# A change to a kernel

A Trainium2 kernel in raw Bass. Each change is traced through the code before it is run; then its result is given, and at the end why.

## The inputs

From the reference program:

~~~python
D_MODEL = 1024
BATCH = 1
SEQ = 1024
DEPTH = 1
GRID_W = 64
CTX_LEN = 256
A_HEADS = 4
A_DQK = 128
A_DV = 256
A_QK_WIDTH = A_HEADS * A_DQK
A_WIDTH = A_HEADS * A_DV
MLSTM_CHUNK = 128
SHORT_CONV_W = 5
B_GROUPS = 4
B_WIDTH = 1024
B_CHUNK = 128
ROWS_PER_CHUNK = B_CHUNK // GRID_W
D_FF = -(-(8 * D_MODEL) // (3 * 256)) * 256
N_MOD = 6
EPS = 1e-6
IN_SIZES = (A_QK_WIDTH, A_QK_WIDTH, A_WIDTH, A_WIDTH, 4 * A_HEADS, B_WIDTH, B_WIDTH, D_MODEL, D_MODEL)
IN_WIDTH = sum(IN_SIZES)
IN_SPLITS = tuple(int(s) for s in np.cumsum(IN_SIZES)[:-1])
kernel_name = 'hybrid_mlstm_gmlp_diffusion_block'
_drawn_inputs = setup_inputs
def setup_inputs(seed: int = 0) -> dict:
    key = jax.random.key(seed)
    ks = jax.random.split(key, 24)
    L, D = DEPTH, D_MODEL
    def nrm(k, shape, scale):
        return jax.random.normal(k, shape, jnp.float32) * scale
    gate_i = nrm(ks[11], (L, 2, A_HEADS), 0.1)
    gate_f = jnp.linspace(3.0, 6.0, A_HEADS, dtype=jnp.float32) + nrm(ks[12], (L, 2, A_HEADS), 0.1)
    gate_b = jnp.stack([gate_i, gate_f], axis=2).reshape(L, 4 * A_HEADS)
    return {
        'x': nrm(ks[0], (BATCH, SEQ, D), 1.0),
        'c': nrm(ks[1], (BATCH, D), 1.0),
        'ctx': nrm(ks[2], (BATCH, CTX_LEN, D), 1.0),
        'c_ctx': nrm(ks[3], (D,), 1.0),
        'w_ada': nrm(ks[4], (L, D, N_MOD * D), 0.5 * D ** -0.5),
        'b_ada': nrm(ks[5], (L, N_MOD * D), 0.02),
        'norm1_g': 1.0 + nrm(ks[6], (L, D), 0.1),
        'norm2_g': 1.0 + nrm(ks[7], (L, D), 0.1),
        'w_in': nrm(ks[8], (L, D, IN_WIDTH), D ** -0.5),
        'conv_w': nrm(ks[9], (L, SHORT_CONV_W, 2 * A_QK_WIDTH), SHORT_CONV_W ** -0.5),
        'conv_b': nrm(ks[10], (L, 2 * A_QK_WIDTH), 0.02),
        'gate_b': gate_b,
        'head_g': 1.0 + nrm(ks[13], (L, A_HEADS, A_DV), 0.1),
        'vnorm_g': 1.0 + nrm(ks[14], (L, B_WIDTH), 0.1),
        'w_spatial': nrm(ks[15], (L, B_GROUPS, B_CHUNK, B_CHUNK), 0.5 * B_CHUNK ** -0.5),
        'b_spatial': 1.0 + nrm(ks[16], (L, B_GROUPS, B_CHUNK), 0.1),
        'w_pa': nrm(ks[17], (L, A_WIDTH, D), A_WIDTH ** -0.5),
        'w_pb': nrm(ks[18], (L, B_WIDTH, D), B_WIDTH ** -0.5),
        'w_out': nrm(ks[19], (L, D, D), D ** -0.5),
        'w_ff1': nrm(ks[20], (L, D, D_FF), D ** -0.5),
        'w_ff3': nrm(ks[21], (L, D, D_FF), D ** -0.5),
        'w_ff2': nrm(ks[22], (L, D_FF, D), D_FF ** -0.5),
        'final_g': 1.0 + nrm(ks[23], (D,), 0.1),
    }
def setup_inputs(seed=0):
    import zlib
    import numpy as np
    out = dict(_drawn_inputs(seed))
    spreads = {}
    factors = {'ctx': 6.6,
     'c_ctx': 3.809,
     'b_ada': 2.676,
     'norm1_g': 3.007,
     'conv_b': 64.0,
     'head_g': 5.695,
     'vnorm_g': 8.0,
     'b_spatial': 4.552,
     'norm2_g': 4.788}
    for name, (base, spread) in spreads.items():
        noise = np.random.default_rng([zlib.crc32(name.encode()), seed]).standard_normal(out[name].shape)
        drawn = base * np.exp(spread * noise) if base else spread * noise
        out[name] = __import__('jax').numpy.asarray(drawn.astype(out[name].dtype))
    for name, factor in factors.items():
        out[name] = (out[name] * factor).astype(out[name].dtype)
    return out
~~~

## The kernel

This version passes the check below. Parts that the changes do not touch are left out, as marked.

~~~python
from contextlib import ExitStack
import concourse.bass as bass
from concourse import mybir
F32 = mybir.dt.float32
F32R = mybir.dt.float32r
I32 = mybir.dt.int32
ALU = mybir.AluOpType
ACT = mybir.ActivationFunctionType
AX = mybir.AxisListType.X
ds = bass.ds
P = 128
D = 1024
KT = D // P
NLAT, NCTX = 1024, 256
LT, CT = NLAT // P, NCTX // P
TT = LT + CT
HALF = 512
HEADS, DQK, DV = 4, 128, 256
L = 128
DFF = 2816
CW = 256
# ... lines 22 to 27 stand in the diff
DVA = DV + 2
QSCALE = 0.25 * DQK ** -0.5
N_H, N_V, N_U, N_PB, N_PA, N_O, N_F = 0, 12, 16, 20, 28, 36, 40
T_H, T_V, T_U, T_PB, T_PA, T_O, T_X, T_F = 0, 40, 56, 64, 80, 96, 112, 120
HT = 10
FT = 12
A, B, C = 0, 1, 2
LINKS_H, LINKS_U, LINKS_O = 76, 4, 8
MAGIC = float(0x5F3759DF)
def tile_of(direction, j):
    if direction == 0:
        return j
    return CT - 1 - j if j < CT else TT + CT - 1 - j
class Chain:
    def __init__(self, eng, semaphore):
        self.eng, self.sem, self.base, self.i, self.per, self.n = eng, semaphore, 0, 0, 0, 0
    def link(self, instruction):
        self.n += 1
        instruction.then_inc(self.sem, 1)
        self.eng.wait_ge(self.sem, self.i * self.per + (self.base + self.n))
    def enter(self, i, per):
        self.base, self.n, self.i, self.per = self.base + self.n, 0, i, per
    def leave(self, passes):
        assert self.n == self.per, (self.n, self.per)
        self.base, self.n, self.i, self.per = self.base + passes * self.per, 0, 0, 0
def build(nc, x, c, ctx, c_ctx, w_ada, b_ada, norm1_g, norm2_g, w_in, conv_w, conv_b, gate_b, head_g,
# ... lines 54 to 57 left out
    ada_v, win_v = rows_first(w_ada), rows_first(w_in)
# ... lines 59 to 62 left out
    with es:
        def sb(name, shape, dt=F32, stack=es):
            return stack.enter_context(nc.sbuf_tensor(name, shape, dt))
        def sem(name):
# ... lines 67 to 72 stand in the diff
        mod = sb("mod", [P, 6, KT])
# ... lines 74 to 82 stand in the diff
            ada_raw = [sb(f"ada_raw{k}", [P, 2 * D], stack=tmp) for k in range(4)]
        whi = [sb(f"whi{k}", [P, 8 * CW], F32R) for k in range(2)]
        wlo = [sb(f"wlo{k}", [P, 8 * CW], F32R) for k in range(2)]
        with ExitStack() as sH:
            ctx_hi = sb("ctx_hi", [P, KT, NCTX], F32R, sH)
            ctx_lo = sb("ctx_lo", [P, KT, NCTX], F32R, sH)
# ... lines 89 to 97 stand in the diff
                nM = sb("nM", [8, NLAT], stack=s1)
                nMr = sb("nMr", [8, NLAT], stack=s1)
                hc = sb("hc", [P, 5, 2, TT], stack=s1)
# ... lines 101 to 108 left out
                WB = sb("WB", [P, 2, NLAT], stack=s1)
                ktok = sb("ktok", [P, TT, DQK], stack=s1)
                vaug = sb("vaug", [P, TT, DVA], stack=s1)
# ... lines 112 to 125 stand in the diff
                    mpv = sb("mpv", [8, TT + 1], stack=s2)
                    dg8 = sb("dg8", [8, 2, 8, TT], stack=s2)
                    zer = sb("zer", [8, L], stack=s2)
                    ones8 = sb("ones8", [8, P], stack=s2)
# ... lines 130 to 172 left out
        PD = [es.enter_context(nc.psum_tensor(f"PD{s}", [P, 2 * HALF], F32)) for s in range(2)]
        PM = es.enter_context(nc.psum_tensor("PM", [P, 4 * HALF], F32))
        consts = sem("consts")
        vec_in = sem("vec_in")
        gate_in = sem("gate_in")
# ... lines 178 to 183 left out
        slot_free = [sem(f"slot_free{s}") for s in range(2)]
        dve_own = sem("dve_own")
        act_own = sem("act_own")
        pool_own = sem("pool_own")
        vecT = sem("vecT")
# ... lines 189 to 194 stand in the diff
        ada_mm = sem("ada_mm")
        adarow_ready = sem("adarow_ready")
        adacol_done = sem("adacol_done")
# ... lines 198 to 210 stand in the diff
        g5_ready = sem("g5_ready")
        head_cols = sem("head_cols")
        conv_done = sem("conv_done")
# ... lines 214 to 245 left out
        sv_done = sem("sv_done")
        y_f32 = sem("y_f32")
        y_hi_d = sem("y_hi_d")
        yb_ready = sem("yb_ready")
# ... lines 250 to 252 left out
        sg_used = sem("sg_used")
# ... lines 254 to 270 left out
        def _(sp):
            for t in range(TT):
                src = ctx_t[:, t, :] if t < CT else x_t[:, t - CT, :]
# ... lines 274 to 278 left out
            def load(n, *sources):
                for half in range(2):
                    for view, col, width in sources:
                        sp.lower_ap_dma(view[:, 4 * half:4 * half + 4, ds(col, width)])
                    sp.wait_ge(w_ready[half], n + 1)
                    at = 0
                    for view, col, width in sources:
                        dst = raw[half][:, :].rearrange("p (k n) -> p k n", k=4)[:, :, at:at + width]
                        sp.dma_start(dst, view[:, 4 * half:4 * half + 4, ds(col, width)])\
                            .then_inc(raw_in[half], 16)
                        at += width
            def load_rows(n, block_no):
                for half in range(2):
                    sp.lower_ap_dma(f2_v[:, ds(block_no * 2 + half, 1), :])
                    sp.wait_ge(w_ready[half], n + 1)
                    dst = raw[half][:, :].rearrange("p (o n) -> p o n", o=1)
                    sp.dma_start(dst, f2_v[:, ds(block_no * 2 + half, 1), :]).then_inc(raw_in[half], 16)
# ... lines 296 to 304 left out
            load_qk(0)
            with sp.Fori(0, HEADS - 1) as h:
                load_vo(h)
# ... lines 308 to 314 stand in the diff
            with sp.Fori(0, 4) as i:
                load(i + N_U, (win_v, i * CW + CU, CW))
            with sp.Fori(0, 4) as i:
                load(i * 2 + N_PB, (win_v, i * CW + CGB, CW))
# ... lines 319 to 331 left out
            last = NFB - 2
# ... lines 333 to 340 left out
        def _(pool):
            own = Chain(pool, pool_own)
            own.link(nc.gpsimd.memset(ident[:, :], 0.0))
# ... lines 344 to 363 stand in the diff
                                        base=0, pattern=[[sign, L]], channel_multiplier=-sign)\
                    .then_inc(consts, 1)
            for pad in (slice(0, PAD), slice(PAD + NLAT, 2 * PAD + NLAT)):
                nc.gpsimd.memset(work[:, :, pad], 0.0).then_inc(consts, 1)
            for pad in (slice(0, PAD), slice(PAD + NCTX, 2 * PAD + NCTX)):
                nc.gpsimd.memset(kcraw[:, pad], 0.0).then_inc(consts, 1)
            nc.gpsimd.memset(vaug[:, :, DV:DVA], 1.0).then_inc(consts, 1)
# ... lines 371 to 381 left out
            pool.wait_ge(spill, 16 * HEADS + 1)
# ... lines 383 to 400 left out
            pool.dma_start(fg[:, :], final_g.rearrange("(o n) -> o n", o=1).to_broadcast([P, D]))\
                .then_inc(fg_in, 16)
# ... lines 403 to 408 stand in the diff
            act.dma_start(rows1[80:88, :], conv_b.rearrange("o (k p) -> (o k) p", p=P)).then_inc(vec_in, 16)
            act.dma_start(rows1[88:128, :], conv_w.rearrange("o m (k p) -> (o m k) p", p=P)).then_inc(vec_in, 16)
            act.dma_start(rows2[0:8, :], head_g.rearrange("o h (k p) -> (o h k) p", p=P)).then_inc(vec_in, 16)
            act.dma_start(rows2[8:16, :], vnorm_g.rearrange("o (k p) -> (o k) p", p=P)).then_inc(vec_in, 16)
            def split_hi(raw_at, buf, free=None):
                if free is not None:
                    act.wait_ge(tile_done, free)
                for half in range(2):
                    act.wait_ge(raw_in[half], raw_at)
# ... lines 418 to 426 stand in the diff
                                              accum_out=rs[:, 0, t:t + 1]))
            for t in range(0, TT, 2):
                act.wait_ge(xT_done, t + 1)
# ... lines 430 to 457 stand in the diff
                act.wait_ge(tile_done, T + 2)
                nc.scalar.activation(work[:, 1, PAD:PAD + NLAT], PD[1][:, :], ACT.Copy).then_inc(slot_free[1], 1)
                act.wait_ge(tile_done, T + 3)
                nc.scalar.activation(kcraw[:, PAD:PAD + NCTX], PD[0][:, 0:NCTX], ACT.Copy)\
                    .then_inc(slot_free[0], 1)
                act.wait_ge(conv_done, h * 3 + 1)
                nc.scalar.activation(WB[:, 0, :], qT[:, :], ACT.Tanh, scale=0.5).then_inc(th_done, 1)
                def v_out(n):
                    s = (3 + n) % 2
                    act.wait_ge(tile_done, T + (4 + n))
                    nc.scalar.activation(vaug[:, 2 * n:2 * n + 2, 0:DV],
                                         PD[s][:, :].rearrange("p (t n) -> p t n", t=2)[:, :, 0:DV],
                                         ACT.Copy).then_inc(slot_free[s], 1)
                act.wait_ge(conv_done, h * 3 + 2)
                nc.scalar.activation(WB[:, 1, :], kT[:, NCTX:], ACT.Tanh, scale=0.5).then_inc(th_done, 1)
                v_out(0)
                act.wait_ge(conv_done, h * 3 + 3)
                nc.scalar.activation(junkH[:, :], kT[:, 0:NCTX], ACT.Tanh, scale=0.5).then_inc(th_done, 1)
# ... lines 476 to 479 left out
                for d in range(2):
                    act.wait_ge(nm_ready, h * 2 + (d + 1))
                    for t in range(LT):
                        at = d * NLAT + t * L
                        i = nc.scalar.activation(WB[:, d, t * L:(t + 1) * L], PM[:, at:at + L], ACT.Exp,
                                                 bias=hc[:, 3, d, CT + t:CT + t + 1])
# ... lines 486 to 489 left out
                for d in range(2):
                    for t in range(LT):
                        at = PAD + t * L
                        i = nc.scalar.activation(work[:, d, at:at + L], work[:, d, at:at + L], ACT.Exp,
                                                 bias=hc[:, 0, d, CT + t:CT + t + 1])
                i.then_inc(d_ready, 1)
                for m in range(2):
                    act.wait_ge(spill, h * 16 + 1)
                    act.wait_ge(tile_done, T + (9 + m))
                    nc.scalar.activation(sgo[:, m, :], PD[m][:, :], ACT.Tanh, scale=0.5).then_inc(slot_free[m], 1)
# ... lines 500 to 512 stand in the diff
                    if cc == 0:
                        split_next(i * 2 + (N_V + 1), B, i * 8 + T_V)
                    else:
                        split_next(i * 2 + (N_V + 2), A, i * 8 + (T_V + 4))
                    for p in range(4):
                        act.wait_ge(tile_done, i * 8 + (T_V + 4 * cc + p + 1))
# ... lines 519 to 526 left out
            nc.scalar.activation(wsp_hi[:, :, :], PM[:, HALF:2 * HALF].rearrange("p (g t) -> p g t", g=4),
                                 ACT.Copy).then_inc(wsp_hi_d, 1)
# ... lines 529 to 613 left out
            for t in range(LT):
                act.wait_ge(slot_free[t % 2], (T_F + 4 + FT * (NFB - 1) + t) // 2 + 2)
                own.link(nc.scalar.activation(junkF[:, :], xs[:, t, :], ACT.Square, accum_out=rs[:, 0, t:t + 1]))
        @block.vector
# ... lines 618 to 625 stand in the diff
                for _ in range(3):
                    own.link(v.tensor_tensor(t, y, y, ALU.mult))
                    own.link(v.tensor_tensor(t, t, a, ALU.mult))
                    own.link(v.tensor_scalar(t, t, -0.5, 1.5, ALU.mult, ALU.add))
                    own.link(v.tensor_tensor(y, y, t, ALU.mult))
            def split_lo(n, buf):
                for half in range(2):
                    at = slice(half * 4 * CW, (half + 1) * 4 * CW)
                    dve.wait_ge(hi_done, n * 2 + (half + 1))
                    v.tensor_tensor(wlo[buf][:, at], raw[half][:, :], whi[buf][:, at].bitcast(F32),
                                    ALU.subtract).then_inc(w_ready[half], 1)
            dve.wait_ge(vecT, 1)
            own.link(v.tensor_copy(cols2[:, :], PM[:, P:P + 16]))
            v.tensor_copy(cols[:, :], PM[:, 0:P]).then_inc(cols_ready, 1)
            dve.wait_ge(cth_ready, 1)
            dve.wait_ge(cols_ready, 1)
            flat = csil[:, :, :].rearrange("p s k -> p (s k)")
# ... lines 643 to 653 stand in the diff
                    .then_inc(xT_read[1], 1)
            dve.wait_ge(ada_mm, KT)
            v.tensor_copy(xtok[0:2, 0:2, :].rearrange("p a b -> p (a b)"), PM[0:2, :]).then_inc(adarow_ready, 1)
            dve.wait_ge(adacol_done, 1)
# ... lines 658 to 708 stand in the diff
                at = slice(j * L, (j + 1) * L)
                own.link(v.tensor_tensor_scan(mrow[:, at], urow[:, at], urow[:, at], mpv[:, j:j + 1],
                                              ALU.max, ALU.max))
                end = slice((j + 1) * L - 1, (j + 1) * L)
# ... lines 713 to 722 left out
            v.tensor_copy(mrow[:, NCTX:], brow[:, TT * P - 1:NCTX - 1:-1]).then_inc(row_ready, 1)
# ... lines 724 to 726 left out
            for k, g in ((0, 4), (1, 3)):
                on_all = PM[:, 160 + 80 * k:240 + 80 * k].rearrange("p (r j) -> p r j", j=TT)
                v.tensor_copy(G5[:, g, 0:4, :], on_all[:, 0:4, :])
                v.tensor_copy(G5[:, g, 4:8, 0:CT], on_all[:, 4:8, CT - 1::-1])
                i = v.tensor_copy(G5[:, g, 4:8, CT:], on_all[:, 4:8, TT - 1:CT - 1:-1])
                i.then_inc(pm_free, 1)
            dve.wait_ge(pm_free, 2)
# ... lines 734 to 740 stand in the diff
                              G5[:, :, :, :].rearrange("p g (d h) t -> p g d (h t)", d=2)[:, :, :, ds(h * TT, TT)])
                taps = cols[:, 80:128].rearrange("p (m t) -> p m t", t=8)
                v.tensor_copy(cwh[:, 0, :].unsqueeze(2), taps[:, :, ds(h, 1)])
                v.tensor_copy(cwh[:, 1, :].unsqueeze(2), taps[:, :, ds(h + HEADS, 1)])
                v.tensor_scalar(hgh[:, :], cols2[:, ds(h * 2, 2)], 0.5, None, ALU.mult)
                for d in range(2):
# ... lines 747 to 753 stand in the diff
                    for m in range(1, TAPS):
                        i = v.scalar_tensor_tensor(out=dst, in0=src[:, m:m + width],
                                                   scalar=cwh[:, which, m + 1:m + 2], in1=dst,
                                                   op0=ALU.mult, op1=ALU.add)
# ... lines 758 to 774 left out
                v.scalar_tensor_tensor(out=kT[:, 0:NCTX], in0=junkH[:, :], scalar=1.0, in1=kT[:, 0:NCTX],
                                       op0=ALU.add, op1=ALU.mult).then_inc(qk_ready, 1)
# ... lines 777 to 788 left out
                dve.wait_ge(s_done, h + 1)
                dve.wait_ge(d_ready, h + 1)
# ... lines 791 to 796 stand in the diff
                            continue
                        bank = PM[:, (2 + d) * HALF:(2 + d) * HALF + DVA - 1]
# ... lines 799 to 801 left out
                        else:
                            dve.wait_ge(c_ready, h * 18 + (2 * j + d - 1))
                            t = tile_of(d, j)
                            v.scalar_tensor_tensor(out=Cst[:, d, (j + 1) % 2, 0:DVA - 1],
                                                   in0=Cst[:, d, j % 2, 0:DVA - 1], scalar=hc[:, 4, d, t:t + 1],
                                                   in1=bank, op0=ALU.mult, op1=ALU.add).then_inc(c_ready, 1)
                    if j < CT:
                        continue
                    for d in range(2):
# ... lines 811 to 813 left out
                        dve.wait_ge(num_done, h * 16 + (2 * (j - CT) + d + 1))
# ... lines 815 to 818 left out
                        first = (j - CT < LT // 2)
# ... lines 820 to 826 left out
                dve.wait_ge(act_own, h * LT + (TT + 1 + LT))
# ... lines 828 to 832 left out
                for m in range(2):
                    dve.wait_ge(sgo_ready, h * 2 + (m + 1))
# ... lines 835 to 841 stand in the diff
                    q = i * 2 + cc
                    for k in range(KT):
# ... lines 844 to 847 left out
                        else:
                            dve.wait_ge(ada2_used, q * KT + (k + 2))
                            v.scalar_tensor_tensor(out=Tacc[:, :], in0=ada2[k % 2][:, :],
                                                   scalar=csil[:, 0, k:k + 1], in1=Tacc[:, :],
                                                   op0=ALU.mult, op1=ALU.add).then_inc(ada2_used, 1)
                    dve.wait_ge(T_mm, q + 1)
                    v.tensor_tensor(mod[:, ds(q + 2, 1), :], PM[:, 0:KT].rearrange("p (o k) -> p o k", o=1),
                                    cols[:, ds(q * KT + 48, KT)].unsqueeze(1), ALU.add).then_inc(mod_ready, 1)
# ... lines 856 to 858 left out
            dve.wait_ge(act_own, TT + 1 + HEADS * LT + LT)
# ... lines 860 to 891 left out
            with dve.Fori(0, 4) as i:
                for m in range(2):
                    split_lo(i * 2 + (N_PB + 1 + m), B if m == 0 else A)
                for m in range(2):
                    at = Mb[:, ds(i * 2 + m, 1), :]
# ... lines 897 to 905 left out
            with dve.Fori(0, 4) as i:
                for m in range(2):
                    split_lo(i * 2 + (N_PA + 1 + m), B if m == 0 else A)
                    at = Mb[:, ds(i * 2 + m, 1), :]
# ... lines 910 to 1004 left out
        def _(pe):
            mm = nc.tensor.matmul
# ... lines 1007 to 1014 left out
            def channels(s, n, buf, m, hi, lo, tile_wait=None):
                w = [q[buf][:, :].rearrange("p (k n) -> p k n", k=KT)[:, :, m * P:(m + 1) * P]
                     for q in (whi, wlo)]
                width = NCTX if hi is ctx_hi else HALF
                for k in range(KT):
                    if k % 4 == 0:
                        ready(n, k // 4)
                    if tile_wait is not None:
                        tile_wait(k)
                    for step, (wk, src) in enumerate(((w[0], hi), (w[0], lo), (w[1], hi))):
                        for e, part in enumerate(halves(src, k)):
                            i = mm(PD[s][:, e * HALF:e * HALF + width], wk[:, k, :], part,
                                   start=(k == 0 and step == 0), stop=(k == KT - 1 and step == 2))
                i.then_inc(tile_done, 1)
            def tokens(s, n, buf, hi, lo, tiles, wait=None):
                w = [q[buf][:, :].rearrange("p (k n) -> p k n", k=KT) for q in (whi, wlo)]
                for e, t in enumerate(tiles):
                    at = slice(t * P, (t + 1) * P)
# ... lines 1033 to 1044 left out
            nc.tensor.transpose(PM[:, P:P + 16], rows2[:, :], ident[0:16, 0:16]).then_inc(vecT, 1)
            for t in range(TT):
                pe.wait_ge(xn_ready, t + 1)
                if t >= 2:
                    pe.wait_ge(xT_read[t % 2], t // 2)
# ... lines 1050 to 1054 left out
            for k in range(KT):
# ... lines 1056 to 1059 left out
                i.then_inc(ada_mm, 1)
            pe.wait_ge(adarow_ready, 1)
            for j in range(2 * KT):
# ... lines 1063 to 1091 stand in the diff
                        at = 80 * kind + 8 * t + 4 * d
                        mm(PM[:, at:at + 4], rows[0:8, t * P:(t + 1) * P], ident[0:8, 4 * d:4 * d + 4],
# ... lines 1094 to 1106 stand in the diff
                pe.wait_ge(pm_free, h * 2 + 2)
                for d, rows in ((0, nM), (1, nMr)):
                    for e in range(2):
                        at = d * NLAT + e * HALF
# ... lines 1111 to 1113 left out
                free(3)
                tokens(1, n + 1, B, ctx_hi, ctx_lo, (0, 1))
# ... lines 1116 to 1124 stand in the diff
                for t in range(TT):
# ... lines 1126 to 1136 stand in the diff
                    pe.wait_ge(slot_free[s], h * 5 + 5)
                for j in range(TT):
# ... lines 1139 to 1151 left out
                    for d in range(2):
# ... lines 1153 to 1155 left out
                        pe.wait_ge(c_ready, h * 18 + (2 * j + d - 1))
                        if j > CT:
                            pe.wait_ge(h_written, h * 16 + (2 * (j - CT) + d - 1))
# ... lines 1159 to 1170 stand in the diff
            with pe.Fori(0, 2) as i:
                for cc in range(2):
                    for p in range(4):
                        pe.wait_ge(slot_free[p % 2], i * 4 + (T_V // 2 + 2 * cc + p // 2 + 1))
# ... lines 1175 to 1178 left out
                    for k in range(KT):
                        last = mm(PM[:, k:k + 1], Tacc[:, k * P:(k + 1) * P], one1[:, :], start=True, stop=True)
                    last.then_inc(T_mm, 1)
# ... lines 1182 to 1185 left out
            with pe.Fori(0, 2) as i:
                for jj in range(4):
# ... lines 1188 to 1194 left out
                    for c8 in range(LT):
                        dst = PM[:, b * NLAT + c8 * P:b * NLAT + (c8 + 1) * P].unsqueeze(1)
                        for step, (src, wk) in enumerate(((vn_hi[b], wsp_hi), (vn_hi[b], wsp_lo),
                                                          (vn_lo[b], wsp_hi))):
                            last = mm(dst, src[:, c8, :], wk[:, g, :], start=(step == 0), stop=(step == 2))
# ... lines 1200 to 1216 left out
            def broadcast_gate(count):
                pe.wait_ge(diag_ready, count)
                pe.wait_ge(ones_ready, 1)
                for e in range(2):
                    last = mm(PM[:, e * HALF:(e + 1) * HALF], onesP[:, :], diag[:, 4 * e:4 * e + 4, :],
# ... lines 1222 to 1233 left out
            for k in range(KT):
                free(T_X + k)
                for t in range(LT):
                    last = nc.tensor.transpose(PD[k % 2][:, t * P:(t + 1) * P], xn[:, t, k * P:(k + 1) * P],
                                               ident[:, :])
                last.then_inc(tile_done, 1)
            def down(T, n):
                w = [q[C][:, :].rearrange("p (k n) -> p k n", k=2) for q in (whi, wlo)]
                for t in range(LT):
                    pe.wait_ge(slot_free[t % 2], T[t])
                    at = slice(t * P, (t + 1) * P)
                    for k in range(2):
                        if t == 0:
                            ready(n, k)
                        for step, (src, wk) in enumerate(((f_hi, w[0]), (f_hi, w[1]), (f_lo, w[0]))):
                            for e in range(2):
                                last = mm(PD[t % 2][:, e * HALF:(e + 1) * HALF], src[:, k, at],
# ... lines 1251 to 1290 left out
~~~

## The check

Each version is built for the chip and then run in the instruction-level simulator with its race detector on. The run must end, and the outputs must be finite and agree with the reference within bounds. A version can fail by a data race, a semaphore race, a deadlock, NaN or inf, wrong values, a read of memory that it has not written, or a refusal by the build. The simulator fills memory that was never written with NaN and refuses most reads of bytes that still belong to an earlier tile.

## Change 1, to the kernel above

~~~diff
--- before.py
+++ after.py
@@ -22,6 +22,7 @@
 NFB = DFF // CW
 EPS = 1e-6
 TAPS = 5
+GM = 40
 PAD = TAPS // 2
 CQ, CK, CV, CO, CG, CU, CVB, CGA, CGB = 0, 512, 1024, 2048, 3072, 3088, 4112, 5136, 6160
 NEG = -1.0e30
@@ -67,6 +68,7 @@
             return es.enter_context(nc.semaphore(name))
         ident = sb("ident", [P, P])
         one1 = sb("one1", [P, 1])
+        gb8 = sb("gb8", [8, 2])
         cols = sb("cols", [P, P])
         cols2 = sb("cols2", [P, 16])
         csil = sb("csil", [P, 2, KT])
@@ -74,9 +76,14 @@
         b1 = sb("b1", [P, 2, 2 * KT])
         a1 = sb("a1", [P, 2, KT])
         a2 = sb("a2", [P, KT])
-        note = sb("note", [P, 12])
+        note = sb("note", [P, 16])
         rs = sb("rs", [P, 4, 16])
         R_hi = sb("R_hi", [P, KT, NLAT], F32R)
+        with ExitStack() as tmp:
+            rows1 = sb("rows1", [P, P], stack=tmp)
+            rows2 = sb("rows2", [16, P], stack=tmp)
+            wg = sb("wg", [P, KT, 16], stack=tmp)
+            wgz = sb("wgz", [P, KT, 2, GM], stack=tmp)
         R_lo = sb("R_lo", [P, KT, NLAT], F32R)
         raw = [sb(f"raw{k}", [P, 4 * CW]) for k in range(2)]
         with ExitStack() as tmp:
@@ -89,9 +96,9 @@
             with ExitStack() as s0:
                 xtok = sb("xtok", [P, TT, D], stack=s0)
                 xnT = sb("xnT", [P, KT, TT * P], stack=s0)
-                rows1 = sb("rows1", [P, P], stack=s0)
-                rows2 = sb("rows2", [16, P], stack=s0)
                 cth = sb("cth", [P, 2 * KT], stack=s0)
+                wg_hi = sb("wg_hi", [P, KT, 2, GM], F32R, s0)
+                wg_lo = sb("wg_lo", [P, KT, 2, GM], F32R, s0)
             with ExitStack() as s1:
                 mask = sb("mask", [P, 2, L], stack=s1)
                 G5 = sb("G5", [P, 5, 8, TT], stack=s1)
@@ -112,14 +119,8 @@
                 Cst = sb("Cst", [P, 2, 2, DVA], stack=s1)
                 junkH = sb("junkH", [P, DV], stack=s1)
                 with ExitStack() as s2:
-                    jrev = sb("jrev", [P, P], stack=s2)
-                    wg = sb("wg", [P, KT, 16], stack=s2)
-                    wg_hi = sb("wg_hi", [P, KT, 16], F32R, s2)
-                    wg_lo = sb("wg_lo", [P, KT, 16], F32R, s2)
-                    gbb = sb("gbb", [P, 16], stack=s2)
-                    gt = sb("gt", [P, TT, 2, 2, HEADS], stack=s2)
-                    gw = sb("gw", [P, 2, TT, 2 * HEADS], stack=s2)
-                    Gp = sb("Gp", [P, 2, 2, TT, 8], stack=s2)
+                    frow = sb("frow", [8, TT * P], stack=s2)
+                    lrow = sb("lrow", [8, TT * P], stack=s2)
                     urow = sb("urow", [8, TT * P], stack=s2)
                     brow = sb("brow", [8, TT * P], stack=s2)
                     mrow = sb("mrow", [8, TT * P], stack=s2)
@@ -189,6 +190,7 @@
         cols_ready = sem("cols_ready")
         cth_ready = sem("cth_ready")
         csil_ready = sem("csil_ready")
+        mod1_ready = sem("mod1_ready")
         xn_ready = sem("xn_ready")
         xT_done = sem("xT_done")
         xT_read = [sem(f"xT_read{s}") for s in range(2)]
@@ -198,13 +200,13 @@
         h_ready = sem("h_ready")
         h_hi = sem("h_hi")
         h_lo = sem("h_lo")
+        wgz_ready = sem("wgz_ready")
         wg_hi_done = sem("wg_hi_done")
+        f_copied = sem("f_copied")
         wg_ready = sem("wg_ready")
         gates_mm = sem("gates_mm")
         sig_arg = sem("sig_arg")
         sig_ln = sem("sig_ln")
-        gp_ready = sem("gp_ready")
-        grow_done = sem("grow_done")
         row_ready = sem("row_ready")
         gcol_done = sem("gcol_done")
         exp_arg = sem("exp_arg")
@@ -308,7 +310,7 @@
                 load_qk(h + 1)
                 spill_ya(h)
             load_vo(HEADS - 1)
-            load(N_V, (win_v, CVB, CW))
+            load(N_V, (win_v, CVB, DQK), (win_v, CVB + DQK, DQK))
             spill_ya(HEADS - 1)
             with sp.Fori(1, 4) as i:
                 load(i + N_V, (win_v, i * CW + CVB, CW))
@@ -344,20 +346,19 @@
             nc.gpsimd.affine_select(out=ident[:, :], in_=ident[:, :], compare_op=ALU.not_equal, fill=1.0,
                                     base=0, pattern=[[-1, P]], channel_multiplier=1).then_inc(consts, 1)
             nc.gpsimd.memset(one1[:, :], 1.0).then_inc(consts, 1)
+            nc.gpsimd.memset(wgz[:, :, :, :], 0.0).then_inc(consts, 1)
             credits = 0
             for s, count in ((w_ready[0], 1), (w_ready[1], 1), (spill, 1), (ada2_used, 2), (mod_ready, 1),
-                             (sv_done, 2), (yb_ready, 2), (sg_used, 1)):
+                             (sv_done, 2), (yb_ready, 2), (sg_used, 1),
+                             (slot_free[0], 1), (slot_free[1], 1)):
                 for _ in range(count):
                     nc.gpsimd.memset(note[:, credits:credits + 1], 0.0).then_inc(s, 1)
                     credits += 1
             pool.wait_ge(h_lo, 2 * KT)
-            own.link(nc.gpsimd.memset(jrev[:, :], 0.0))
-            nc.gpsimd.affine_select(out=jrev[:, :], in_=jrev[:, :], compare_op=ALU.not_equal, fill=1.0,
-                                    base=1 - P, pattern=[[1, P]], channel_multiplier=1).then_inc(consts, 1)
+            pool.wait_ge(gates_mm, 1)
             nc.gpsimd.memset(zer[:, :], 0.0).then_inc(consts, 1)
             nc.gpsimd.memset(ones8[:, :], 1.0).then_inc(consts, 1)
             nc.gpsimd.memset(mpv[:, :], 0.0).then_inc(consts, 1)
-            nc.gpsimd.memset(Gp[:, :, :, :, :], 0.0).then_inc(consts, 1)
             own.link(nc.gpsimd.memset(mask[:, :, :], 0.0))
             for d, sign in ((0, 1), (1, -1)):
                 nc.gpsimd.affine_select(out=mask[:, d, :], in_=mask[:, d, :], compare_op=ALU.is_ge, fill=NEG,
@@ -403,6 +404,12 @@
         @block.scalar
         def _(act):
             own = Chain(act, act_own)
+            act.dma_start(wg[:, :, :], win_v[:, :, CG:CG + 16]).then_inc(gate_in, 16)
+            for d in range(2):
+                for kind in range(2):
+                    at = 8 * d + 4 * kind
+                    act.dma_start(gb8[4 * d:4 * d + 4, kind:kind + 1],
+                                  gate_b[:, at:at + 4].rearrange("o (h e) -> (o h) e", e=1)).then_inc(gate_in, 16)
             for at, v in ((0, c), (8, c_ctx.rearrange("(o n) -> o n", o=1)), (16, norm1_g), (24, norm2_g)):
                 act.dma_start(rows1[at:at + KT, :], v.rearrange("o (k p) -> (o k) p", p=P)).then_inc(vec_in, 16)
             act.dma_start(rows1[32:80, :], b_ada.rearrange("o (k p) -> (o k) p", p=P)).then_inc(vec_in, 16)
@@ -418,9 +425,11 @@
                     nc.scalar.activation(whi[buf][:, half * 4 * CW:(half + 1) * 4 * CW], raw[half][:, :],
                                          ACT.Copy).then_inc(hi_done, 1)
             def split_next(n, buf, free):
-                split_hi(n * 16 + 80, buf, free)
+                split_hi(n * 16 + 96, buf, free)
             act.wait_ge(cols_ready, 1)
             nc.scalar.activation(cth[:, :], cols[:, 0:2 * KT], ACT.Tanh, scale=0.5).then_inc(cth_ready, 1)
+            act.wait_ge(wgz_ready, 4)
+            nc.scalar.activation(wg_hi[:, :, :, :], wgz[:, :, :, :], ACT.Copy).then_inc(wg_hi_done, 1)
             for t in range(TT):
                 act.wait_ge(x_in[t], 16)
                 own.link(nc.scalar.activation(xnT[:, 0, 0:D], xtok[:, t, :], ACT.Square,
@@ -430,28 +439,28 @@
                 nc.scalar.activation(xnT[:, :, t * P:(t + 1) * P],
                                      PD[0][:, :].rearrange("p (k t) -> p k t", k=KT), ACT.Copy)\
                     .then_inc(xT_read[0], 1)
-            for n in range(2 * KT):
-                k = n % KT
-                act.wait_ge(h_ready, n + 1)
-                dst, src = (R_hi[:, k, :], xnT[:, k, NCTX:]) if n < KT else (ctx_hi[:, k, :], xnT[:, k, 0:NCTX])
-                nc.scalar.activation(dst, src, ACT.Copy).then_inc(h_hi, 1)
-            act.wait_ge(h_lo, 2 * KT)
-            act.dma_start(wg[:, :, :], win_v[:, :, CG:CG + 16]).then_inc(gate_in, 16)
-            act.dma_start(gbb[:, :], gate_b.to_broadcast([P, 16])).then_inc(gate_in, 16)
-            act.wait_ge(gate_in, 32)
-            nc.scalar.activation(wg_hi[:, :, :], wg[:, :, :], ACT.Copy).then_inc(wg_hi_done, 1)
+            act.wait_ge(mod1_ready, 1)
+            act.wait_ge(xT_read[1], TT // 2)
+            act.wait_ge(xT_read[0], TT // 2)
+            for k in range(KT):
+                for s, dst, src in ((0, R_hi, xnT[:, k, NCTX:]), (1, ctx_hi, xnT[:, k, 0:NCTX])):
+                    nc.scalar.activation(dst[:, k, :], src, ACT.Identity, scale=a1[:, s, k:k + 1],
+                                         bias=b1[:, s, k:k + 1]).then_inc(h_hi, 1)
+            act.wait_ge(ada_mm, KT)
+            split_hi(32, A)
+            act.wait_ge(gates_mm, 1)
+            for (at, width), src in (((0, NCTX), PM[32:GM, NLAT:NLAT + NCTX]), ((NCTX, NLAT), PM[32:GM, 0:NLAT])):
+                nc.scalar.activation(frow[:, at:at + width], src, ACT.Copy).then_inc(f_copied, 1)
             act.wait_ge(sig_arg, 1)
-            own.link(nc.scalar.activation(gw[:, 1, :, :], gw[:, 0, :, :], ACT.Exp, scale=-1.0))
-            nc.scalar.activation(gw[:, 1, :, :], gw[:, 1, :, :], ACT.Ln, bias=1.0).then_inc(sig_ln, 1)
+            own.link(nc.scalar.activation(lrow[:, :], lrow[:, :], ACT.Exp, scale=-1.0))
+            nc.scalar.activation(lrow[:, :], lrow[:, :], ACT.Ln, bias=1.0).then_inc(sig_ln, 1)
             act.wait_ge(exp_arg, 1)
             nc.scalar.activation(G5[:, 1, :, :], G5[:, 1, :, :], ACT.Exp).then_inc(g5_ready, 1)
             nc.scalar.activation(G5[:, 2, :, :], G5[:, 2, :, :], ACT.Exp, scale=-1.0).then_inc(g5_ready, 1)
             nc.scalar.activation(G5[:, 4, :, :], G5[:, 4, :, :], ACT.Exp).then_inc(g5_ready, 1)
-            act.wait_ge(consts, 14)
+            act.wait_ge(consts, 13)
             with act.Fori(0, HEADS) as h:
                 T = h * HT + T_H
-                act.wait_ge(slot_free[1], h * 5 + 1)
-                split_hi(h * 64 + 32, A)
                 act.wait_ge(tile_done, T + 1)
                 nc.scalar.activation(work[:, 0, PAD:PAD + NLAT], PD[0][:, :], ACT.Copy).then_inc(slot_free[0], 1)
                 split_hi(h * 64 + 48, B)
@@ -500,13 +509,13 @@
                     act.wait_ge(slot_free[m], h * 5 + 6)
                     nc.scalar.activation(sgo[:, m, :], sgo[:, m, :], ACT.Identity, scale=hgh[:, m:m + 1],
                                          bias=hgh[:, m:m + 1]).then_inc(sgo_ready, 1)
+                split_hi(h * 64 + 96, A)
                 own.enter(h, LT)
                 for n, t in enumerate((4, 3, 5, 2, 6, 1, 7, 0)):
                     act.wait_ge(h_written, h * 16 + (10 + n // 2 * 2))
                     own.link(nc.scalar.activation(junkH[:, :], Hh[:, t, :], ACT.Square,
                                                   accum_out=rs[:, 0, t:t + 1]))
                 own.leave(HEADS)
-            split_next(N_V, A, T_V)
             act.wait_ge(pm_free, 10)
             with act.Fori(0, 2) as i:
                 for cc in range(2):
@@ -618,8 +627,8 @@
         def _(dve):
             own = Chain(dve, dve_own)
             v = nc.vector
-            def rsqrt(n, count):
-                s, a, y, t = (rs[:, k, 0:n] for k in range(4))
+            def rsqrt(n, count, first=0):
+                s, a, y, t = (rs[:, k, first:n] for k in range(4))
                 own.link(v.tensor_scalar(a, s, 1.0 / count, EPS, ALU.mult, ALU.add))
                 own.link(v.tensor_scalar(t.bitcast(I32), a.bitcast(I32), 1, None, ALU.logical_shift_right))
                 own.link(v.tensor_scalar(y.bitcast(I32), t.bitcast(I32), -1.0, MAGIC, ALU.mult, ALU.add))
@@ -643,11 +652,22 @@
             own.link(v.scalar_tensor_tensor(out=flat, in0=cth[:, :], scalar=1.0, in1=cols[:, 0:2 * KT],
                                             op0=ALU.add, op1=ALU.mult))
             v.tensor_scalar(flat, flat, 0.5, None, ALU.mult).then_inc(csil_ready, 1)
-            dve.wait_ge(act_own, TT)
-            rsqrt(TT, D)
-            for t in range(TT):
-                v.tensor_scalar(xtok[:, t, :], xtok[:, t, :], rs[:, 2, t:t + 1], None, ALU.mult)\
-                    .then_inc(xn_ready, 1)
+            dve.wait_ge(gate_in, 16 * 5)
+            dve.wait_ge(consts, 3)
+            for kind in range(2):
+                for d in range(2):
+                    at = 32 * kind + 4 * d
+                    i = v.tensor_copy(wgz[:, :, d, at:at + 4], wg[:, :, 8 * d + 4 * kind:8 * d + 4 * kind + 4])
+                    i.then_inc(wgz_ready, 1)
+            for first, end in ((0, 4), (4, 7), (7, TT)):
+                dve.wait_ge(act_own, end)
+                rsqrt(end, D, first)
+                for t in range(first, end):
+                    v.tensor_scalar(xtok[:, t, :], xtok[:, t, :], rs[:, 2, t:t + 1], None, ALU.mult)\
+                        .then_inc(xn_ready, 1)
+            dve.wait_ge(wg_hi_done, 1)
+            v.tensor_tensor(wg_lo[:, :, :, :], wgz[:, :, :, :], wg_hi[:, :, :, :].bitcast(F32), ALU.subtract)\
+                .then_inc(wg_ready, 1)
             for t in range(1, TT, 2):
                 dve.wait_ge(xT_done, t + 1)
                 v.tensor_copy(xnT[:, :, t * P:(t + 1) * P], PD[1][:, :].rearrange("p (k t) -> p k t", k=KT))\
@@ -658,51 +678,45 @@
             own.link(v.tensor_tensor(b1[:, :, :], PM[:, 0:4 * KT].rearrange("p (j s) -> p s j", s=2),
                                      cols[:, 32:48].unsqueeze(1).to_broadcast([P, 2, 2 * KT]), ALU.add))
             for s in range(2):
-                own.link(v.scalar_tensor_tensor(out=a1[:, s, :], in0=b1[:, s, KT:2 * KT], scalar=1.0,
-                                                in1=cols[:, 16:24], op0=ALU.add, op1=ALU.mult))
+                i = v.scalar_tensor_tensor(out=a1[:, s, :], in0=b1[:, s, KT:2 * KT], scalar=1.0,
+                                           in1=cols[:, 16:24], op0=ALU.add, op1=ALU.mult)
+                if s == 0:
+                    own.link(i)
+            i.then_inc(mod1_ready, 1)
+            dve.wait_ge(mod1_ready, 1)
             dve.wait_ge(xT_read[0], TT // 2)
             dve.wait_ge(xT_read[1], TT // 2)
+            h32 = xtok[:, :, :].rearrange("p t n -> p (t n)")
             for n in range(2 * KT + 1):
                 if n < 2 * KT:
-                    k, s = n % KT, n // KT
-                    span = xnT[:, k, NCTX:] if s == 0 else xnT[:, k, 0:NCTX]
-                    v.tensor_scalar(span, span, a1[:, s, k:k + 1], b1[:, s, k:k + 1], ALU.mult, ALU.add)\
-                        .then_inc(h_ready, 1)
+                    k, s = n // 2, n % 2
+                    src = xnT[:, k, NCTX:] if s == 0 else xnT[:, k, 0:NCTX]
+                    at = k * TT * P + (0 if s == 0 else NLAT)
+                    v.tensor_scalar(h32[:, at:at + (NLAT if s == 0 else NCTX)], src, a1[:, s, k:k + 1],
+                                    b1[:, s, k:k + 1], ALU.mult, ALU.add).then_inc(h_ready, 1)
                 if n >= 1:
-                    k, s = (n - 1) % KT, (n - 1) // KT
+                    k, s = (n - 1) // 2, (n - 1) % 2
+                    at = k * TT * P + (0 if s == 0 else NLAT)
                     dve.wait_ge(h_hi, n)
-                    if s == 0:
-                        v.tensor_tensor(R_lo[:, k, :], xnT[:, k, NCTX:], R_hi[:, k, :].bitcast(F32),
-                                        ALU.subtract).then_inc(h_lo, 1)
-                    else:
-                        v.tensor_tensor(ctx_lo[:, k, :], xnT[:, k, 0:NCTX], ctx_hi[:, k, :].bitcast(F32),
-                                        ALU.subtract).then_inc(h_lo, 1)
-            dve.wait_ge(wg_hi_done, 1)
-            v.tensor_tensor(wg_lo[:, :, :], wg[:, :, :], wg_hi[:, :, :].bitcast(F32), ALU.subtract)\
-                .then_inc(wg_ready, 1)
+                    dve.wait_ge(h_ready, n)
+                    hi, lo = ((R_hi, R_lo), (ctx_hi, ctx_lo))[s]
+                    v.tensor_tensor(lo[:, k, :], h32[:, at:at + (NLAT if s == 0 else NCTX)],
+                                    hi[:, k, :].bitcast(F32), ALU.subtract).then_inc(h_lo, 1)
+            split_lo(N_H, A)
             dve.wait_ge(gates_mm, 1)
-            own.link(v.tensor_tensor(gt[:, :, :, :, :].rearrange("p t d k h -> p t (d k h)"),
-                                     PM[:, 0:16 * TT].rearrange("p (t g) -> p t g", g=16),
-                                     gbb[:, :].unsqueeze(1).to_broadcast([P, TT, 16]), ALU.add))
-            f_gates = gt[:, :, :, 1, :]
-            shape4 = [P, TT, 2, HEADS]
-            fw = [gw[:, k, :, :].rearrange("p t (d h) -> p t d h", d=2) for k in range(2)]
-            own.link(v.tensor_scalar(fw[0], f_gates, -1.0, None, ALU.mult))
-            v.tensor_tensor(fw[0], fw[0], f_gates, ALU.max).then_inc(sig_arg, 1)
-            dve.wait_ge(consts, 7)
-            for d in range(2):
-                v.tensor_copy(Gp[:, 0, d, :, 4 * d:4 * d + 4], gt[:, :, d, 0, :]).then_inc(gp_ready, 1)
+            own.link(v.tensor_scalar(urow[:, 0:NCTX], PM[0:8, NLAT:NLAT + NCTX], gb8[:, 0:1], None, ALU.add))
+            own.link(v.tensor_scalar(urow[:, NCTX:], PM[0:8, 0:NLAT], gb8[:, 0:1], None, ALU.add))
+            dve.wait_ge(f_copied, 2)
+            own.link(v.tensor_scalar(frow[:, :], frow[:, :], gb8[:, 1:2], None, ALU.add))
+            v.scalar_tensor_tensor(out=lrow[:, :], in0=frow[:, :], scalar=-1.0, in1=frow[:, :],
+                                   op0=ALU.mult, op1=ALU.max).then_inc(sig_arg, 1)
             dve.wait_ge(sig_ln, 1)
-            for d in range(2):
-                own.link(v.tensor_scalar(fw[0][:, :, d, :], f_gates[:, :, d, :], 0.0, None, ALU.min))
-                v.tensor_tensor(Gp[:, 1, d, :, 4 * d:4 * d + 4], fw[0][:, :, d, :], fw[1][:, :, d, :],
-                                ALU.subtract).then_inc(gp_ready, 1)
-            dve.wait_ge(grow_done, 1)
-            v.tensor_copy(urow[:, 0:D], PD[0][0:8, :]).then_inc(slot_free[0], 1)
-            v.tensor_copy(urow[:, D:], PD[1][0:8, 0:NCTX]).then_inc(slot_free[1], 1)
+            own.link(v.scalar_tensor_tensor(out=frow[:, :], in0=frow[:, :], scalar=0.0, in1=lrow[:, :],
+                                            op0=ALU.min, op1=ALU.subtract))
+            dve.wait_ge(consts, 6)
             for j in range(TT):
                 at = slice(j * L, (j + 1) * L)
-                i = v.tensor_tensor_scan(brow[:, at], PM[0:8, at], zer[:, :], 0.0, ALU.add, ALU.add)
+                i = v.tensor_tensor_scan(brow[:, at], frow[:, at], zer[:, :], 0.0, ALU.add, ALU.add)
             own.link(i)
             own.link(v.tensor_tensor(urow[:, :], urow[:, :], brow[:, :], ALU.subtract))
             for j in range(TT):
@@ -734,7 +748,7 @@
             own.link(v.tensor_tensor(G5[:, 1, :, :], G5[:, 0, :, :], G5[:, 4, :, :], ALU.subtract))
             v.tensor_tensor(G5[:, 4, :, :], G5[:, 3, :, :], G5[:, 4, :, :], ALU.subtract).then_inc(exp_arg, 1)
             dve.wait_ge(g5_ready, 3)
-            dve.wait_ge(consts, 14)
+            dve.wait_ge(consts, 13)
             with dve.Fori(0, HEADS) as h:
                 own.enter(h, LINKS_H)
                 v.tensor_copy(hc[:, :, :, :],
@@ -747,7 +761,6 @@
                     i = v.tensor_copy(selm[:, d, :], ident[0:8, ds(h + HEADS * d, 1)].to_broadcast([8, P]))
                 i.then_inc(head_cols, 1)
                 dve.wait_ge(head_cols, h + 1)
-                split_lo(h * 3 + N_H, A)
                 def conv(dst, src, which, width):
                     own.link(v.tensor_scalar(dst, src[:, 0:width], cwh[:, which, 1:2], cwh[:, which, 0:1],
                                              ALU.mult, ALU.add))
@@ -791,6 +804,7 @@
                 for d in range(2):
                     v.tensor_tensor(work[:, d, PAD:PAD + NLAT], PM[:, 0:NLAT], work[:, d, PAD:PAD + NLAT],
                                     ALU.mult).then_inc(sw_ready, 1)
+                split_lo(h * 3 + (N_H + 3), A)
                 for j in range(TT):
                     for d in range(2):
                         if j == TT - 1:
@@ -835,7 +849,6 @@
                     v.tensor_tensor(sgo[:, m, :], PM[:, m * NLAT:(m + 1) * NLAT], sgo[:, m, :], ALU.mult)\
                         .then_inc(pm_free, 1)
                 own.leave(HEADS)
-            split_lo(N_V, A)
             with dve.Fori(0, 2) as i:
                 for cc in range(2):
                     split_lo(i * 2 + (N_V + 1 + cc), B if cc == 0 else A)
@@ -1063,29 +1076,25 @@
                 i = mm(PM[:, 2 * j:2 * j + 2], xtok[0:2, j // KT, (j % KT) * P:(j % KT + 1) * P], ident[0:2, 0:2],
                        start=True, stop=True)
             i.then_inc(adacol_done, 1)
-            pe.wait_ge(h_lo, 2 * KT)
             pe.wait_ge(wg_ready, 1)
-            for t in range(TT):
-                hi, lo = (ctx_hi, ctx_lo) if t < CT else (R_hi, R_lo)
-                at = slice(t * P, (t + 1) * P) if t < CT else slice((t - CT) * P, (t - CT + 1) * P)
-                for k in range(KT):
-                    for step, (src, wk) in enumerate(((hi, wg_hi), (hi, wg_lo), (lo, wg_hi))):
-                        i = mm(PM[:, 16 * t:16 * t + 16], src[:, k, at], wk[:, k, :],
-                               start=(k == 0 and step == 0), stop=(k == KT - 1 and step == 2))
+            for k in range(KT):
+                pe.wait_ge(h_lo, 2 * k + 2)
+                for d in range(2):
+                    for step, (wk, src, csrc) in enumerate(((wg_hi, R_hi, ctx_hi), (wg_hi, R_lo, ctx_lo),
+                                                            (wg_lo, R_hi, ctx_hi))):
+                        if d == 0:
+                            parts = (src[:, k, 0:HALF], src[:, k, HALF:], csrc[:, k, :])
+                        else:
+                            parts = (src[:, k, NLAT - 1:HALF - 1:-1], src[:, k, HALF - 1::-1], csrc[:, k, ::-1])
+                        for at, part in zip((0, HALF, NLAT), parts):
+                            i = mm(PM[0:GM, at:at + (HALF if at < NLAT else NCTX)], wk[:, k, d, :], part,
+                                   start=(k == 0 and step == 0 and d == 0),
+                                   stop=(k == KT - 1 and step == 2 and d == 1))
             i.then_inc(gates_mm, 1)
-            pe.wait_ge(consts, 3)
-            for kind in range(2):
-                pe.wait_ge(gp_ready, 2 * kind + 2)
-                for j in range(TT):
-                    if kind == 1:
-                        dst = PM[0:8, j * L:(j + 1) * L]
-                    else:
-                        dst = PD[j // KT][0:8, (j % KT) * L:(j % KT + 1) * L]
-                    for d, order in ((0, ident), (1, jrev)):
-                        i = mm(dst, Gp[:, kind, d, tile_of(d, j), :], order[:, :], start=(d == 0), stop=(d == 1))
-            i.then_inc(grow_done, 1)
+            for m in range(2):
+                pe.wait_ge(slot_free[m], 1)
+                channels(m, N_H, A, m, R_hi, R_lo)
             pe.wait_ge(row_ready, 1)
-            pe.wait_ge(consts, 5)
             for kind, (fwd, bwd) in enumerate(((urow, revr), (brow, mrow))):
                 for t in range(TT):
                     for d, rows in ((0, fwd), (1, bwd)):
@@ -1094,13 +1103,10 @@
                            start=True, stop=True)
             mm(PM[:, 160:320], ones8[:, :], dg8[:, :, :, :].rearrange("p k r j -> p (k r j)"),
                start=True, stop=True).then_inc(gcol_done, 1)
-            with pe.Fori(0, HEADS) as h:
+            def head(h, last):
                 def free(c):
                     pe.wait_ge(slot_free[c % 2], h * 5 + (c // 2 + 1))
                 n = h * 3 + N_H
-                for m in range(2):
-                    free(m)
-                    channels(m, n, A, m, R_hi, R_lo)
                 free(2)
                 channels(0, n, A, 1, ctx_hi, ctx_lo)
                 pe.wait_ge(head_cols, h + 1)
@@ -1116,9 +1122,6 @@
                 for p in range(4):
                     free(4 + p)
                     tokens(p % 2, n + 1, B, R_hi, R_lo, (2 * p, 2 * p + 1))
-                for m in range(2):
-                    free(8 + m)
-                    channels(m, n + 2, A, m, R_hi, R_lo)
                 pe.wait_ge(qk_ready, h * 2 + 2)
                 pe.wait_ge(nm_ready, h * 2 + 2)
                 pe.wait_ge(wb_ready, h + 1)
@@ -1126,11 +1129,15 @@
                     at = t * P if t < CT else NLAT + (t - CT) * P
                     i = nc.tensor.transpose(PM[:, at:at + P], kT[:, t * P:(t + 1) * P], ident[:, :])
                 i.then_inc(ktr_done, 1)
+                free(8)
+                channels(0, n + 2, A, 0, R_hi, R_lo)
                 pe.wait_ge(ktok_ready, h * 2 + 1)
                 for t in range(LT):
                     i = mm(PM[:, t * L:(t + 1) * L], kT[:, NCTX + t * L:NCTX + (t + 1) * L],
                            qT[:, t * L:(t + 1) * L], start=True, stop=True)
                 i.then_inc(s_done, 1)
+                free(9)
+                channels(1, n + 2, A, 1, R_hi, R_lo)
                 pe.wait_ge(ktok_ready, h * 2 + 2)
                 pe.wait_ge(kw_ready, h * 2 + 2)
                 for s in range(2):
@@ -1159,12 +1166,19 @@
                         mm(bank, work[:, d, PAD + lat:PAD + lat + L], vaug[:, t, 0:DVA - 1], start=True, stop=False)
                         mm(bank, WB[:, d, lat:lat + L], Cst[:, d, j % 2, 0:DVA - 1], start=False, stop=True)\
                             .then_inc(num_done, 1)
+                if not last:
+                    for m in range(2):
+                        free(10 + m)
+                        channels(m, n + 3, A, m, R_hi, R_lo)
                 pe.wait_ge(hn_ready, h + 1)
                 for m in range(2):
                     for t in range(LT):
                         at = m * NLAT + t * P
                         i = nc.tensor.transpose(PM[:, at:at + P], Hh[:, t, m * P:(m + 1) * P], ident[:, :])
                 i.then_inc(yt_done, 1)
+            with pe.Fori(0, HEADS - 1) as h:
+                head(h, False)
+            head(HEADS - 1, True)
             def free(T):
                 pe.wait_ge(slot_free[T % 2], T // 2 + 1)
             pe.wait_ge(pm_free, 2 * HEADS + 2)
~~~

### Trace

1. Hunks in order.
 - GM=40; new `gb8`; `note` 16 wide. `rows1`, `rows2` and `wg` move to a stack freed before `R_lo`, and `wgz` is added there. `wg_hi/lo` move into s0. s2 loses `jrev`, `gbb`, `gt`, `gw`, `Gp` and gains `frow`, `lrow`.
 - Semaphores `mod1_ready`, `wgz_ready`, `f_copied` are added; `gp_ready` and `grow_done` go.
 - SP: the N_V load takes two sources. Pool: memset `wgz`, `slot_free` credits, wait on `gates_mm`. ACT: gate DMAs early, h_hi from `xnT`, frow copies, qk split moved to the end of the previous head.
 - DVE: staged rsqrt, `wgz` copies, `h32` in `xtok`, row-form gates, moved `split_lo`. PE: gates to PM[0:40], q/k channels pulled ahead, `head()`.

2. Early stack. rows1 512 + rows2 512 + wg 512 + wgz 8·2·40·4=2560 is 4096 bytes, exactly `R_lo[:,0,:]`. Could the first R_lo write (DVE, n=1) hit live data? PE's reads of rows1/rows2 end at `vecT`, which DVE waited for. `wg` is read only by DVE itself. `wgz` is read by ACT, closed by `dve.wait_ge(wg_hi_done, 1)`, and by DVE's own wg_lo, many linked instructions earlier. The DMAs into wg are closed by `gate_in` 16·5 (one wg plus four gb8).

3. Space in s0. R_hi, R_lo, whi+wlo: 3·32768=98304. raw 8192, ctx 16384. Small tensors: ident 512, one1 32, gb8 32 (padded), cols 512, cols2 64, csil 64, mod 192, b1 128, a1 64, a2 32, note 64, rs 256 = 1952. s0: 81920+64+5120=87104. Total 211936 against about 212,800, so about 900 bytes remain. For s1/s2, growth is 10240-4672=5568 bytes; the sizes in lines 101 to 108 and 130 on are left out, so that total cannot be formed.

4. `wg_hi/lo` lie under s1/s2 bytes and PE reads them until `gates_mm`. Pool waits `gates_mm` before zer and mask. ACT waits it before frow, DVE before urow. `split_hi(32,A)` and `split_lo(N_H,A)` come earlier, but they write whi/wlo, which overlay only ada_raw; both engines wait `ada_mm` KT.

5. Constants: ident 1, one1 2, wgz 3, zer 4, ones8 5, mpv 6, mask 8, work 10, kcraw 12, vaug 13. The waits 3, 6 and 13 match. PE's dropped wait for 5 covered ones8; `row_ready` comes after DVE's `consts` 6. Credits: 11+2=13 columns of 16.

6. Gate columns. gate_b is (direction, kind, head), so `8*d+4*kind` is right for both weights and bias. wgz places i at 0..7 and f at 32..39, direction 1 in rows 4..7. Every gb8 row is filled. Pool's zeros precede the copies (`consts` 3), and ACT waits `wgz_ready` 4.

7. Normalisation. For 0..4, 4..7, 7..10, `act_own` reaches `end` before each rsqrt; ACT's later rs writes are other columns. The ACT link count stays TT+1 before the heads, as `h*LT + (TT+1+LT)` needs.

8. h values. Is `h32` over `xtok` safe? 10240 floats both ways; PE's transposes are closed by xT_done/xT_read and the ada column reads by `adacol_done`. n=0: h_ready 1. n=1: the second h is issued, then `h_hi` 1 and `h_ready` 1 allow lo 0. n=16: 16 and 16. ACT's order (k, s) equals n=2k+s. ACT's different rounding of hi is absorbed, because lo = h32-hi. a1/b1 are closed by `mod1_ready` and the s=0 link. PE waits `h_lo` 2, then 4, up to 16.

9. Gate matmuls. Regions 0, 512 and 1024 are three banks, each started once at k=0, step 0, d=0. Direction 0's zero columns let direction 1 add to rows 4..7. Reversed slices: 1023..512, 511..0, ctx 255..0, which match `tile_of` with reversal inside tiles. The Trainium skill does not say that a moving operand may not step by -1; the descriptor form is an ordinary step. Earlier PM readers (b1) finish before `h_lo` 2.

10. Reading the gates. ACT reads PM[32:40] while DVE reads PM[0:8] in the same banks. Is that a bank collision? The Trainium skill's PSUM page puts collisions at bank × 32-partition quadrant and measured different quadrants as clean; these are quadrants 1 and 0. ACT's start at 32 with output at 0 is aligned. frow, lrow and the links give min(f,0)-ln(1+exp(-|f|)), and DVE waits `f_copied` 2 and `sig_ln`. Scan inputs both start in quadrant 0.

11. First q/k channels. PD was last read at xT_read, which precedes h_lo. slot_free starts at 1 from Pool, and ACT adds only after tile_done, so the wait for 1 has one source. Then PE writes PM columns after row_ready, after both gate reads.

12. Head loop counts. raw_in: h=0 split at 96, h=3 at 288 = 256 + 32 from the two-source N_V load. n=13: 13·16+96=304. Tiles per head: 3..10 in the head, then 11 and 12 for the next; the total stays 40. `free(10+m)` waits h·5+6, the sgo release.

13. Does the early split overwrite whi[A]? ACT has passed `tile_done` T+10 for m=1, the last use of A. DVE's wlo[A] follows hi_done. Number h·3+3 keeps the order; h=3 gives 12=N_V, replacing the removed pair.

14. Deadlock: DVE at split n+3 needs ACT after sgo, which needs tile 10. PE reaches it after `s_done`, needing split n+2 and v releases. SP's load 3h+3 needs w_ready 3h+4, met by split n+2, and sits before spill_ya(h). The sgo wait on spill concerns head h-1. No cycle appears. `split_lo` has no link, so LINKS_H holds.

15. ACT may now write `work` for head h+1 before head h's final transposes. PE's reads of work precede tile 11, and matmuls complete in order; ACT has passed its squares, so every h_written has come. Whether lines 811 to 832 use work as scratch is left out. The numerator bank's definition is left out too. Its old slot wait was only h·5+5, while sgo could still occupy PD, so the printed waits suit PM.

16. Forecast: no fault follows from the printed lines. The riskiest new access is ACT's write into `work` one head early, closed by `tile_done` T+1 behind PE's numerator matmuls; next is the space margin of about 900 bytes. A pass is expected.

Verdict before the run: it passes the check (chance of passing: 77 in 100).

### Result

The version passed the check.

## Why change 1 passed

A near version deadlocked:

~~~text
DeadlockException: Deadlock detected!
simulate(): machine quiescent with 35 timeline(s) still parked — deadlock:
  core 0 I-1596: parked on SemWait { wait: SyncWait { sync_type: semaphore, id: 144, ant_name: Some("wg_hi_done"), wait_mode: sem_ge_imm, wait_value: Some(1), wait_reg: None }, receive_overhead_ns: 7 }
  core 0 I-3495: parked on SemWait { wait: SyncWait { sync_type: semaphore, id: 136, ant_name: Some("xT_read1"), wait_mode: sem_ge_imm, wait_value: Some(1), wait_reg: None }, receive_overhead_ns: 29 }
[cut]
~~~

From that version to this one:

~~~diff
--- before.py
+++ after.py
@@ -429,4 +429,6 @@
             act.wait_ge(cols_ready, 1)
             nc.scalar.activation(cth[:, :], cols[:, 0:2 * KT], ACT.Tanh, scale=0.5).then_inc(cth_ready, 1)
+            act.wait_ge(wgz_ready, 4)
+            nc.scalar.activation(wg_hi[:, :, :, :], wgz[:, :, :, :], ACT.Copy).then_inc(wg_hi_done, 1)
             for t in range(TT):
                 act.wait_ge(x_in[t], 16)
@@ -438,6 +440,4 @@
                                      PD[0][:, :].rearrange("p (k t) -> p k t", k=KT), ACT.Copy)\
                     .then_inc(xT_read[0], 1)
-            act.wait_ge(wgz_ready, 4)
-            nc.scalar.activation(wg_hi[:, :, :, :], wgz[:, :, :, :], ACT.Copy).then_inc(wg_hi_done, 1)
             act.wait_ge(mod1_ready, 1)
             act.wait_ge(xT_read[1], TT // 2)
@@ -653,10 +653,4 @@
                                             op0=ALU.add, op1=ALU.mult))
             v.tensor_scalar(flat, flat, 0.5, None, ALU.mult).then_inc(csil_ready, 1)
-            for first, end in ((0, 4), (4, 7), (7, TT)):
-                dve.wait_ge(act_own, end)
-                rsqrt(end, D, first)
-                for t in range(first, end):
-                    v.tensor_scalar(xtok[:, t, :], xtok[:, t, :], rs[:, 2, t:t + 1], None, ALU.mult)\
-                        .then_inc(xn_ready, 1)
             dve.wait_ge(gate_in, 16 * 5)
             dve.wait_ge(consts, 3)
@@ -666,4 +660,10 @@
                     i = v.tensor_copy(wgz[:, :, d, at:at + 4], wg[:, :, 8 * d + 4 * kind:8 * d + 4 * kind + 4])
                     i.then_inc(wgz_ready, 1)
+            for first, end in ((0, 4), (4, 7), (7, TT)):
+                dve.wait_ge(act_own, end)
+                rsqrt(end, D, first)
+                for t in range(first, end):
+                    v.tensor_scalar(xtok[:, t, :], xtok[:, t, :], rs[:, 2, t:t + 1], None, ALU.mult)\
+                        .then_inc(xn_ready, 1)
             dve.wait_ge(wg_hi_done, 1)
             v.tensor_tensor(wg_lo[:, :, :, :], wgz[:, :, :, :], wg_hi[:, :, :, :].bitcast(F32), ALU.subtract)\
~~~

The easiest break was a cycle in the prologue. PE's transpose of t=3 waits `xT_read[1]` 1, which only DVE's odd-tile copies raise, and DVE first passes `dve.wait_ge(wg_hi_done, 1)`. So ACT must produce `wg_hi` without needing tile 3. The protecting line is ACT's `nc.scalar.activation(wg_hi...)` placed before the squares and before the `xT_done` loop.

In the near version it stood after that loop. ACT served t=0 and t=2, then needed `xT_done` 5 for t=4. PE was parked on `xT_read1` 1 before t=3, and DVE on `wg_hi_done` 1. The message prints both of those waits. ACT's own wait is cut, so its place is inferred from the code.

The DVE hunks are needed too. With ACT waiting `wgz_ready` 4 before its squares, DVE must do the four `wgz` copies before `dve.wait_ge(act_own, end)`. Moving only ACT's lines would leave ACT waiting for `wgz_ready` and DVE for `act_own` 4 (not run). The copies themselves need only `gate_in` 80 and `consts` 3. The rule comes from the code: each engine's waits are passed in its program order, and no wait may depend on work behind it.

On a chip. No chip run of this version is shown, and a pass in the simulator leaves that open.

The trace in hindsight. The forecast was right, but no step tested the prologue cycle that the near version shows. Step 14's "No cycle appears" traced only the head loop; step 6 noted `wgz_ready` 4 without following ACT's and DVE's order. Step 2 is false in "many linked instructions earlier": between `wg_lo` and the first `R_lo` write the code prints two `own.link` calls, for `b1` and for `a1` with s=0. The other counts recompute, including 211936 bytes, 13 constants, 13 credits and raw_in 304.

Step 3 assumed padding and left the s1/s2 total open; step 15 rested on left-out lines. The pass settles both space totals for the build, the race doubts for the simulator only, and the reversed operand for the build and the simulator.

To carry over. When a cast and its residual are moved into a prologue where ACT and DVE alternately drain PE's tiles, walk each engine's waits in program order for the first four tiles. Check that neither engine waits for the other's new result ahead of a drain or input that the other needs before it produces that result.
